# A change to a kernel

A Trainium2 kernel in raw Bass. Each change is traced through the code before it is run; then its result is given, and at the end why.

## The inputs

From the reference program:

~~~python
D_MODEL = 1024
BATCH = 1
SEQ = 1024
DEPTH = 1
HG_HEADS = 4
HG_DK = 128
HG_DV = 128
HG_WIDTH = HG_HEADS * HG_DK
HG_CHUNK = 64
DA_HEADS = 4
DA_HEAD = 64
DA_VDIM = 2 * DA_HEAD
DA_QK_WIDTH = DA_HEADS * 2 * DA_HEAD
DA_WIDTH = DA_HEADS * DA_VDIM
Q_BLOCK = 128
ROPE_THETA = 10000.0
N_GROUPS = 4
EXPERTS_PER_GROUP = 8
N_EXPERTS = N_GROUPS * EXPERTS_PER_GROUP
TOP_K = 2
D_FF_EXPERT = 512
MOE_BLOCK = 128
EPS = 1e-6
IN_COLS = 4 * HG_WIDTH + 2 * DA_QK_WIDTH + DA_WIDTH + 2 * D_MODEL
HEAD_DIM = 64
MIX_WIDTH = D_MODEL
A_HEADS = (MIX_WIDTH // 2) // HEAD_DIM
A_KV_HEADS = 2
A_GROUP = A_HEADS // A_KV_HEADS
B_HEADS = (MIX_WIDTH // 2) // HEAD_DIM
WINDOW = 128
BLOCK = 128
D_FF = 4 * D_MODEL
A_Q_W = A_HEADS * HEAD_DIM
A_KV_W = A_KV_HEADS * HEAD_DIM
B_W = B_HEADS * HEAD_DIM
IN_SPLITS = tuple(np.cumsum([A_Q_W, A_KV_W, A_KV_W, B_W, B_W, B_W]).tolist())
IN_WIDTH = A_Q_W + 2 * A_KV_W + 3 * B_W + B_HEADS
_drawn_inputs = setup_inputs
def setup_inputs(seed=0):
    out = dict(first_inputs(seed))
    for name, value in second_inputs(seed + 1).items():
        if name != "x":
            out[name + "_2"] = value
    return out
def setup_inputs(seed=0):
    import zlib
    import numpy as np
    out = dict(_drawn_inputs(seed))
    spreads = {}
    factors = {'hg_out_norm': 3.116,
     'b_router_group': 3.491,
     'attn_norm_g_2': 5.658,
     'q_norm_a_2': 8.0,
     'k_norm_a_2': 8.0,
     'sink_logits_2': 193.978,
     'q_norm_b_2': 8.0,
     'k_norm_b_2': 8.0,
     'mlp_norm_g_2': 3.506}
    for name, (base, spread) in spreads.items():
        noise = np.random.default_rng([zlib.crc32(name.encode()), seed]).standard_normal(out[name].shape)
        drawn = base * np.exp(spread * noise) if base else spread * noise
        out[name] = __import__('jax').numpy.asarray(drawn.astype(out[name].dtype))
    for name, factor in factors.items():
        out[name] = (out[name] * factor).astype(out[name].dtype)
    return out
~~~

## The kernel

This version passes the check below. Parts that the changes do not touch are left out, as marked.

~~~python
from contextlib import ExitStack
import math
import numpy as np
import concourse.bass as bass
import concourse.mybir as mybir
from concourse.alu_op_type import AluOpType as ALU
ACT = mybir.ActivationFunctionType
AX = mybir.AxisListType
F32, F32R, BF16, I32 = mybir.dt.float32, mybir.dt.float32r, mybir.dt.bfloat16, mybir.dt.int32
P = 128
S, D = 1024, 1024
NT, ND = S // P, D // P
# ... lines 13 to 17 left out
DA_H, DA_D = 4, 64
# ... lines 19 to 26 left out
HD, AH, AKV, BH = 64, 8, 2, 8
# ... lines 28 to 49 left out
    def at(self, name, kb, shape, dt=F32):
# ... lines 51 to 61 left out
        at = self.mem.at
# ... lines 63 to 73 left out
    def sem(self, name):
        self.nsem += 1
        self.sems.append(self.nc.alloc_semaphore(name=f"{name}_{self.nsem}"))
        return self.sems[-1]
# ... lines 78 to 87 left out
class FirstColumns:
    BETWEEN = 3
    def __init__(self, v, w, cols, gain, raw_kb, hi_kb, lo_kb, gain_kb, small_kb, ready, free, link_name):
        at, sem = v.mem.at, v.sem
# ... lines 92 to 97 left out
        self.hi_done, self.lo_done = sem("first_hi_done"), sem("first_lo_done")
# ... lines 99 to 109 left out
    def high(self, act, ks):
        for k in ks:
            act.wait_ge(self.landed[k // 4], 16)
            act.activation(self.hi[:, k, :], self.raw_of(k), ACT.Copy).then_inc(self.hi_done, 1)
    def low(self, dve, ks):
        for k in ks:
            dve.wait_ge(self.hi_done, k + 1)
            dve.tensor_tensor(self.lo[:, k, :], self.raw_of(k), self.hi[:, k, :].bitcast(F32), ALU.subtract).then_inc(self.lo_done, 1)
# ... lines 118 to 125 left out
    def act_high(self, act, t):
        for h in range(2):
            act.wait_ge(self.turned, 2 * t + h + 1)
            act.activation(self.part(self.v.act_hi, t, h), self.turned_part(t, h), ACT.Copy).then_inc(self.act_hi_done, 1)
# ... lines 130 to 159 left out
    def multiply(self, pe, t):
# ... lines 161 to 165 left out
        for k in range(ND):
            if t == 0:
                pe.wait_ge(self.lo_done, k + 1)
# ... lines 169 to 180 left out
class FirstOfInput(FirstColumns):
# ... lines 182 to 220 left out
    def vector(self, dve):
        _, then = chain(dve, self.link)
        self.norm(dve, then, 0, self.xs(0))
        self.low(dve, range(ND // 2))
        self.act_low(dve, 0)
        self.low(dve, range(ND // 2, ND))
# ... lines 227 to 239 left out
        at = v.mem.at
# ... lines 241 to 277 left out
        _, then = chain(dve, self.link)
# ... lines 279 to 295 left out
class Tile:
    def __init__(self, kind, parts, cols, act, k, first, last, b0=0):
        self.kind, self.parts, self.cols, self.act, self.k = kind, parts, cols, act, k
        self.first, self.last, self.b0 = first, last, b0
        self.after = None
        self.units = NT if kind == "nat" else 2 * (cols // P)
class Ring:
    def __init__(self, v):
        self.v = v
        self.landed = [v.sem(f"w_landed{i}") for i in range(RING)]
        self.hi_done, self.lo_done = v.sem("w_hi_done"), v.sem("w_lo_done")
    def load_first(self, sp, tiles):
        for i in range(RING):
            (ap, c0, c1), = tiles[i].parts
            sp.dma_start(self.v.w_raw[:, i, c0:c1], ap).then_inc(self.landed[i], 16)
    def high_first(self, act):
        for i in range(RING):
            act.wait_ge(self.landed[i], 16)
            act.activation(self.v.w_hi[:, i, :], self.v.w_raw[:, i, :], ACT.Copy).then_inc(self.hi_done, 1)
    def low_first(self, pool):
        for i in range(RING):
            pool.wait_ge(self.hi_done, i + 1)
            pool.tensor_tensor(self.v.w_lo[:, i, :], self.v.w_raw[:, i, :], self.v.w_hi[:, i, :].bitcast(F32), ALU.subtract).then_inc(self.lo_done, 1)
# ... lines 319 to 321 left out
class LastColumns:
    def __init__(self, v, w, gain, act, raw_kb, hi_kb, lo_kb, gain_kb, junk_kb, xs_kb, start, free, freed, xs=4, junk_dt=F32):
        at, sem = v.mem.at, v.sem
# ... lines 325 to 333 left out
        self.hi_done, self.lo_done = sem("last_hi_done"), sem("last_lo_done")
# ... lines 335 to 343 left out
    def high(self, act):
        for k in range(ND):
            act.wait_ge(self.landed[k // 4], 16)
            act.activation(self.hi[:, k, :], self.raw[:, k, :], ACT.Copy).then_inc(self.hi_done, 1)
    def low(self, pool):
        for k in range(ND):
            pool.wait_ge(self.hi_done, k + 1)
            pool.tensor_tensor(self.lo[:, k, :], self.raw[:, k, :], self.hi[:, k, :].bitcast(F32), ALU.subtract).then_inc(self.lo_done, 1)
    def multiply(self, pe, t):
# ... lines 353 to 359 left out
        for k in range(ND):
            if t == 0:
                pe.wait_ge(self.lo_done, k + 1)
# ... lines 363 to 403 left out
def dense_stage(v, tiles, dve_program, act_steps=None, act_after=None, sp_before=None, sp_steps=None, sems=None, prelude=None, tail=None, ring=None, head=None):
    nc, sem = v.nc, v.sem
    started = RING if ring else 0
    ring = ring or Ring(v)
    landed, hi_done, lo_done, used = ring.landed, ring.hi_done, ring.lo_done, sem("w_used")
# ... lines 409 to 411 left out
    with nc.Block() as block:
        @block.sync
        def _(sp):
            def load(sp, i):
                if i >= RING:
                    sp.wait_ge(lo_done, i - RING + 1)
                for ap, c0, c1 in turns[i][0].parts:
# ... lines 419 to 433 left out
        for i, (tile, units, n) in enumerate(turns):
            count[i % RING] += 16 * len(tile.parts)
# ... lines 436 to 442 left out
        def _(act):
            def high(act, i):
# ... lines 445 to 448 left out
                act.activation(v.w_hi[:, i % RING, :cols], v.w_raw[:, i % RING, :cols], ACT.Copy).then_inc(hi_done, 1)
# ... lines 450 to 463 left out
        def _(pool):
            def low(pool, i):
                cols = turns[i][0].cols
                pool.wait_ge(hi_done, i + 1)
                pool.tensor_tensor(v.w_lo[:, i % RING, :cols], v.w_raw[:, i % RING, :cols],
                                   v.w_hi[:, i % RING, :cols].bitcast(F32), ALU.subtract).then_inc(lo_done, 1)
            if head:
                head.gpsimd(pool)
            for i in range(started, len(turns)):
                low(pool, i)
# ... lines 474 to 485 left out
        def _(pe):
# ... lines 487 to 496 left out
            for i, (tile, units, n) in enumerate(turns):
                pe.wait_ge(lo_done, i + 1)
# ... lines 499 to 530 left out
class Heads:
    def __init__(self, v, name, dst, heads, at_kb):
        at, sem = v.mem.at, v.sem
        self.dst, self.h = dst, heads
        self.sq = at(name + "_sq", at_kb, [P, heads * HD])
        self.ss = at(name + "_ss", at_kb + 2, [P, NT, heads])
        self.rt = at(name + "_rt", at_kb + 2.25, [P, NT, heads])
        self.r = at(name + "_r", at_kb + 2.5, [P, NT, heads])
        self.tmp = at(name + "_tmp", at_kb + 2.75, [P, NT, heads])
# ... lines 540 to 578 left out
    at = v.mem.at
# ... lines 580 to 587 left out
GATE_BLOCKS, HG_BLOCKS = 2 * ND, ND
BLOCK_MM = 3 * ND
class GateColumns:
    def __init__(self, v):
        at, sem = v.mem.at, v.sem
# ... lines 593 to 599 left out
        self.hi_done, self.lo_done = sem("gate_hi_done"), sem("gate_lo_done")
        self.ready, self.read = sem("gate_ready"), sem("gate_read")
        self.stored = [sem(f"gate_stored{i}") for i in range(2)]
        self.drop_to = 2 * HG_BLOCKS + 12
    def raw_of(self, b):
        return (self.raw[b % 2] if b else self.raw_first)[:, :, :]
    def bank_of(self, n):
        if n < 2 * HG_BLOCKS:
            return (1, 5)[n % 2]
        return (7, 1)[n % 2] if n < self.drop_to else 7
    def read_before(self, n):
        same = [m for m in range(n) if self.bank_of(m) == self.bank_of(n) and (m < 2 * HG_BLOCKS) == (n < 2 * HG_BLOCKS)]
        return same[-1] + 1 if same else 0
    def load(self, sp, b):
        if b >= 2:
            sp.wait_ge(self.lo_done, b - 1)
        c = COL["gate_hg"] + b * P
        sp.dma_start(self.raw_of(b), self.v.d["w_in"][:, c:c + P].rearrange("(k p) c -> p k c", p=P)).then_inc(self.landed[b % 2], 16)
    def high(self, act, b):
# ... lines 619 to 621 left out
        act.activation(self.hi[b % 2][:, :, :], self.raw_of(b), ACT.Copy).then_inc(self.hi_done, 1)
    def low(self, pool, b):
        pool.wait_ge(self.hi_done, b + 1)
        pool.tensor_tensor(self.lo[b % 2][:, :, :], self.raw_of(b), self.hi[b % 2][:, :, :].bitcast(F32), ALU.subtract).then_inc(self.lo_done, 1)
    def matmuls(self, pe):
        v = self.v
        for n in range(2 * GATE_BLOCKS):
            b, half = divmod(n, 2)
            t = slice(half * N, half * N + N)
            pe.wait_ge(self.lo_done, b + 1)
# ... lines 632 to 644 left out
    def keep(self, act, n):
# ... lines 646 to 648 left out
        act.activation(self.staged[:, n % 2, :], self.v.bank[self.bank_of(n)][:, :], ACT.Copy).then_inc(self.read, 1)
# ... lines 650 to 653 left out
def project1_stage(v):
    nc, at, sem, d = v.nc, v.mem.at, v.sem, v.d
# ... lines 656 to 674 left out
    v.gates = GateColumns(v)
# ... lines 676 to 720 left out
    def dve_program(dve):
        done, then = chain(dve, link)
# ... lines 723 to 728 left out
        def norm(name, heads, gain, before, meanwhile=None):
            n = 8 * index[name]
            for t in range(NT) if n else ():
                dve.wait_ge(ready, n + t + 1)
                heads.take(dve, then, v.bank[t][:, :], t, free)
            dve.wait_ge(free, n + NT)
            for t in range(NT):
                heads.stat(dve, then, t)
            heads.mean(dve)
            heads.inverse(dve, then)
            for t in range(NT):
                heads.scale(dve, then, t, gains[:, gain, :])
                rotate(dve, done, then, heads.dst(t), cos[:, t, :], sin[:, t, :], rot, turned_in)
# ... lines 742 to 754 left out
def hgrn_stage(v):
    nc, at, sem, d = v.nc, v.mem.at, v.sem, v.d
    gates = v.gates
# ... lines 758 to 789 left out
    with nc.Block() as block:
        @block.sync
        def _(sp):
# ... lines 793 to 797 left out
            for b in range(HG_BLOCKS):
                gates.load(sp, b + 2)
                if b == HG_BLOCKS - 2:
# ... lines 801 to 805 left out
        def _(act):
# ... lines 807 to 817 left out
            def rows(h):
                for half in range(2):
# ... lines 820 to 823 left out
                    act.activation(k_rows[:, 4 * half:4 * half + 4, :],
                                   v.bank[0][:, :].rearrange("p (t c) -> p t c", t=4), ACT.Copy).then_inc(rows_done, 1)
# ... lines 826 to 880 left out
        def _(pool):
            pool.memset(scT[:, :, :, :], 0.0).then_inc(zero, 1)
            gates.low(pool, 0)
            gates.low(pool, 1)
            for h in range(HG_H):
                gates.low(pool, h + 2)
                pool.wait_ge(ops, 4 * h + 2)
                pool.dma_start(by_tile(v.hqT[:, h, :]), d["hog"][:, h * HG_D:(h + 1) * HG_D].rearrange("(t p) c -> p t c", p=P)).then_inc(hog_in[h], 16)
            gates.low(pool, 6)
            gates.low(pool, 7)
# ... lines 891 to 1001 left out
        def _(pe):
            v.gate_matmuls = gates.matmuls(pe)
            done = [0]
            def fill(n):
                for _ in range(n):
                    next(v.gate_matmuls)
                done[0] += n
            def chunk_rows(c):
                return slice(c % 2 * CHUNK, c % 2 * CHUNK + CHUNK)
            def out_of(c):
                return v.bank[6 + c // 8][chunk_rows(c), c // 2 % 4 * P:(c // 2 % 4 + 1) * P]
            for h in range(HG_H):
                hc = slice(h * P, (h + 1) * P)
                fill(FILL[h][0])
                pe.wait_ge(ops, 4 * h + 3)
                if h:
                    pe.wait_ge(scT_done, h)
                for c in range(NCH):
                    t = slice(c * CHUNK, (c + 1) * CHUNK)
                    mm = pe.matmul(v.bank[4][chunk_rows(c), c // 2 * CHUNK:(c // 2 + 1) * CHUNK],
                                   k_rel[:, t], q_rel[:, t], start=True, stop=True)
                mm.then_inc(scores, 1)
                pe.wait_ge(ops, 4 * h + 4)
                for half in range(2):
                    if h or half:
                        pe.wait_ge(rows_done, 2 * h + half)
                    for t in range(4):
                        tt = 4 * half + t
                        mm = pe.transpose(v.bank[0][:, t * P:(t + 1) * P], k_end[:, tt * P:(tt + 1) * P], v.ident[:, :])
                    mm.then_inc(tr_done, 1)
                for half in range(2):
                    fill(FILL[h][1 + half])
                    n = 2 * h + half
                    pe.wait_ge(rows_done, n + 1)
                    if n:
                        pe.wait_ge(state_done, 8 * n)
                    for c in range(8 * half, 8 * half + 8):
                        r = chunk_rows(c)
                        mm = pe.matmul(own_sum(c), k_rows[r, c // 2, :], v.hv[r, c // 2, hc], start=True, stop=True)
                    mm.then_inc(u_done, 1)
                pe.wait_ge(scT_done, h + 1)
                for half in range(2):
                    fill(FILL[h][3 + half])
                    if h:
                        pe.wait_ge(o_gated, 2 * h - 1 + half)
                    mine = range(8 * half, 8 * half + 8)
                    for tt in range(4 * half, 4 * half + 4):
                        pair = (2 * tt, 2 * tt + 1)
                        for c in pair:
                            r = chunk_rows(c)
                            pe.matmul(out_of(c), scT[r, h % 2, tt, :], v.hv[r, tt, hc], start=True, stop=(c == 0))
                        for c in pair:
                            if c:
                                pe.wait_ge(state_done, NCH * h + c)
                                mm = pe.matmul(out_of(c), q_dec[h % 2][:, c * CHUNK:(c + 1) * CHUNK], st[:, c - 1, :], start=False, stop=True)
                    mm.then_inc(o_done, 1)
            fill(2 * HG_BLOCKS * BLOCK_MM - done[0])
def split_scores(pe, v, pair, q_hi, k_hi, q_both, k_both, nk):
    for c0 in range(0, nk, N):
        c = slice(c0, min(c0 + N, nk))
        pe.matmul(pair[:, c], q_hi, k_hi[:, c], start=True, stop=False)
        mm = pe.matmul(pair[:, c], q_both, k_both[:, c], start=False, stop=(c.stop < nk))
    return pe.matmul(pair[:, nk - P:nk], v.ident_bf[:, :], v.mask_bf[:, :], start=False, stop=True)
def diff_attention_stage(v):
    nc, at, sem, d = v.nc, v.mem.at, v.sem, v.d
    gates = v.gates
    dv = at("dv_rows", FREE, [P, NT, DA_W])
    aT = at("aT", FREE + 16, [P, 2, S])
    q_at = (FREE + 24, FREE + 96)
    q_dup = [at(f"q_dup{i}", q_at[i], [P, 2, DA_H, P], F32R) for i in range(2)]
    q_lo = [at(f"q_lo{i}", q_at[i] + 4, [P, 2, DA_H, P], F32R) for i in range(2)]
    o = at("o_da", FREE + 32, [P, NT, DA_W])
    v.o_da = o
    k_both = at("k_both", FREE + 48, [P, 2, DA_H, S], F32R)
    probs = at("probs", FREE + 80, [P, 2, 2, S])
    small = FREE + 104
    lam = at("lam", small, [P, 4])
    nmax, sums, inv, coef = (at(n, small + 0.125 + 0.125 * i, [P, 4, 2]) for i, n in enumerate(("nmax", "sums", "inv", "coef")))
    ssum, root, itmp = (at(f"oda_{i}", small + 0.625 + 0.125 * i, [P, NT, DA_H]) for i in range(3))
    junk = at("junk", small + 1, [P, 2 * DA_D])
    v.da_rinv = at("da_rinv", CONST + 6, [P, NT, DA_H])
    v.out_gains = at("out_gains", CONST + 6.125, [P, 2])
# ... lines 1084 to 1090 stand in the diff
    turned_low, turned_high, low_read, high_read = sem("turned_low"), sem("turned_high"), sem("low_read"), sem("high_read")
    weighed, weigh_read, squared = sem("weighed"), sem("weigh_read"), sem("squared")
    sum_done, root_done = sem("sum_done"), sem("root_done")
    units = [(i, h) for i in range(NT) for h in range(DA_H)]
    n_units = len(units)
    highs = np.cumsum([0] + [int(i >= 4) for i, _ in units]).tolist()
    LOW, HIGH = v.bank[4], v.bank[5]
    SIDES = (1, 0)
    FIRST_FILL, FILL = 16, (20, 20, 18, 14, 9, 6, 4, 1)
    fills = [(FILL[i] // 2, FILL[i] - FILL[i] // 2) for i, _ in units]
    FIRST = 2 * HG_BLOCKS
    total = np.cumsum([FIRST_FILL] + [x for pair in fills for x in pair]).tolist()
    full_at = [next(j for j, n in enumerate(total) if n >= BLOCK_MM * (m + 1)) for m in range(FIRST)]
    parts = {(p, f): [FIRST + m for m in range(FIRST) if full_at[m] == 1 + 2 * p + f] for p in range(n_units) for f in range(2)}
    done_by = [parts[p, 0] + parts[p, 1] for p in range(n_units)]
    def half_rows(a):
        return slice(a * DA_D, (a + 1) * DA_D)
    def prepares(p):
        i, h = units[p]
        return i + 1 if h == 1 and i + 1 < NT else None
    with nc.Block() as block:
        @block.sync
        def _(sp):
            sp.dma_start(lam_in[:, :, :], d["da_lambda"].rearrange("(o a) c -> o a c", o=1).broadcast_to([P, 4, DA_D])).then_inc(lam_loaded, 16)
            with nc.allow_non_contiguous_dma("gains by partition"):
                sp.dma_start(v.out_gains[:, 0:1], d["hg_out_norm"].rearrange("o p -> p o")).then_inc(lam_loaded, 16)
                sp.dma_start(v.out_gains[:, 1:2], d["da_out_norm"].rearrange("o p -> p o")).then_inc(lam_loaded, 16)
            for t in range(NT):
                sp.dma_start(dv[:, t, :], d["dv"][t * P:(t + 1) * P, :]).then_inc(dv_in[t], 16)
            gates.load(sp, HG_BLOCKS + 2)
            for p, (i, h) in enumerate(units):
                t = i + 2 if h == 2 else 1
                if p == 0 or h == 2 and t < NT:
                    sp.wait_ge(tr_ready, 2 * t)
                    sp.dma_start(v.dq_rows[:, :], d["dq"][t * P:(t + 1) * P, :]).then_inc(v.rows_in, 16)
                    sp.dma_start(v.dk_rows[:, :], d["dk"][t * P:(t + 1) * P, :]).then_inc(v.rows_in, 16)
                for n in done_by[p]:
                    if n % 2 == 0 and n // 2 + 3 < GATE_BLOCKS:
                        gates.load(sp, n // 2 + 3)
                    gates.store(sp, n)
        def tile_of(x, t):
            return x[:, :, t * P:(t + 1) * P]
        def heads(bank, r):
            return bank[r, :].rearrange("p (h t) -> p h t", h=DA_H)
        def out_of(p):
            return v.bank[6][:, p % 2 * P:p % 2 * P + P]
        @block.scalar
        def _(act):
# ... lines 1139 to 1147 stand in the diff
                    act.activation(tile_of(k_both[r, a], t), heads(HIGH, r), ACT.Copy).then_inc(k_high, 1)
            def turn_out(p):
                act.wait_ge(turned_low, p + 1)
                if p >= 2:
                    act.wait_ge(weighed, p - 1)
                c = min((units[p][0] + 1) * P, N)
                act.activation(aT[:, p % 2, :c], LOW[:, :c], ACT.Copy).then_inc(low_read, 1)
            def out(p):
                i, h = units[p]
                act.wait_ge(weighed, p + 1)
                act.wait_ge(mixed, p + 1)
                if p == 0:
                    act.wait_ge(v.hg_kept, 16 * HG_H)
                if p:
                    act.wait_ge(squared, p)
                x, scale = out_of(p), inv[:, p % 4, 0:1]
                act.activation(junk[:, :], x, ACT.Square, scale=scale, accum_out=ssum[:, i, h:h + 1]).then_inc(squared, 1)
                act.activation(o[:, i, h * P:(h + 1) * P], x, ACT.Copy, scale=scale).then_inc(weigh_read, 1)
            def gate_columns(p, f):
                for n in parts[p, f]:
                    gates.keep(act, n)
                    if n % 2 and n // 2 + 2 < GATE_BLOCKS:
                        gates.high(act, n // 2 + 2)
            prepare(0)
            act.wait_ge(lam_dot, 1)
            act.activation(lam[:, 0:2], lam[:, 0:2], ACT.Exp).then_inc(lam_exp, 1)
            for p, (i, h) in enumerate(units):
                nk = (i + 1) * P
                for j, a in enumerate(SIDES):
                    act.wait_ge(maxed, 2 * p + j + 1)
                    if p >= 2:
                        act.wait_ge(mixed, p - 1)
                        if a == 0:
                            act.wait_ge(turned_low, p - 1)
                            if highs[p - 1]:
                                act.wait_ge(turned_high, highs[p - 1])
                    act.activation(probs[:, p % 2, a, :nk], v.pair[a][:, :nk], ACT.Exp, bias=nmax[:, p % 4, a:a + 1],
                                   accum_out=sums[:, p % 4, a:a + 1]).then_inc(exped, 1)
                    if a == SIDES[0]:
                        gate_columns(p, 0)
                if p >= 2:
                    turn_out(p - 2)
                if prepares(p):
                    prepare(prepares(p))
                gate_columns(p, 1)
                if p >= 3:
                    out(p - 3)
            turn_out(n_units - 2)
            out(n_units - 3)
            turn_out(n_units - 1)
            out(n_units - 2)
            out(n_units - 1)
            act.wait_ge(sum_done, 1)
            act.activation(root[:, :, :], ssum[:, :, :], ACT.Sqrt).then_inc(root_done, 1)
            for i in range(2):
                act.wait_ge(gates.stored[i], 16 * GATE_BLOCKS)
        @block.gpsimd
        def _(pool):
            for i in range(2):
# ... lines 1207 to 1219 stand in the diff
                dve.wait_ge(k_high, 2 * t + 2)
                for a in range(2):
                    r, other = half_rows(a), half_rows(1 - a)
                    dve.tensor_tensor(tile_of(k_both[other, a], t), heads(HIGH, r), tile_of(k_both[r, a], t).bitcast(F32), ALU.subtract).then_inc(k_low, 1)
            def mix(p):
                s, nk = p % 4, (units[p][0] + 1) * P
                dve.wait_ge(exped, 2 * p + 2)
                then(dve.reciprocal(inv[:, s, :], sums[:, s, :]))
                then(dve.scalar_tensor_tensor(out=coef[:, s, 0:1], in0=sums[:, s, 0:1], scalar=inv[:, s, 1:2], in1=lam[:, 3:4],
                                              op0=ALU.mult, op1=ALU.mult))
                a_ = probs[:, p % 2, 0, :nk]
                dve.scalar_tensor_tensor(out=a_, in0=probs[:, p % 2, 1, :nk], scalar=coef[:, s, 0:1],
                                         in1=a_, op0=ALU.mult, op1=ALU.add).then_inc(mixed, 1)
            def turn_out(p):
                nk = (units[p][0] + 1) * P
                if nk > N:
                    dve.wait_ge(turned_high, highs[p + 1])
                    if p >= 2:
                        dve.wait_ge(weighed, p - 1)
                    dve.tensor_copy(aT[:, p % 2, N:nk], HIGH[:, :nk - N]).then_inc(high_read, 1)
            dve.wait_ge(lam_loaded, 48)
            pairs = lam_in[:, :, :].rearrange("p (a b) c -> p a b c", b=2)
            then(dve.tensor_tensor(lam_pr[:, :, :], pairs[:, :, 0, :], pairs[:, :, 1, :], ALU.mult))
            then(dve.tensor_scalar(v.out_gains[:, 1:2], v.out_gains[:, 1:2], 1.0 - LAM_INIT, None, ALU.mult))
            dve.tensor_reduce(lam[:, 0:2], lam_pr[:, :, :], AX.X, ALU.add).then_inc(lam_dot, 1)
            prepare(0)
            dve.wait_ge(lam_exp, 1)
            then(dve.tensor_tensor(lam[:, 2:3], lam[:, 1:2], lam[:, 0:1], ALU.subtract))
            then(dve.tensor_scalar(lam[:, 3:4], lam[:, 2:3], -LAM_INIT, None, ALU.add))
            for p, (i, h) in enumerate(units):
                nk = (i + 1) * P
                for j, a in enumerate(SIDES):
                    dve.wait_ge(scored, 2 * p + j + 1)
                    dve.tensor_reduce(nmax[:, p % 4, a:a + 1], v.pair[a][:, :nk], AX.X, ALU.max, negate=True).then_inc(maxed, 1)
                if p >= 1:
                    mix(p - 1)
                if p >= 2:
                    turn_out(p - 2)
                if prepares(p):
                    prepare(prepares(p))
            mix(n_units - 1)
            turn_out(n_units - 2)
            turn_out(n_units - 1)
            dve.wait_ge(squared, n_units)
            dve.tensor_scalar(ssum[:, :, :], ssum[:, :, :], 1.0 / (2 * DA_D), EPS, ALU.mult, ALU.add).then_inc(sum_done, 1)
            dve.wait_ge(root_done, 1)
            inverse_root(dve, then, v.da_rinv[:, :, :], ssum[:, :, :], root[:, :, :], itmp[:, :, :])
        @block.tensor
        def _(pe):
            def fill(n):
                for _ in range(n):
                    next(v.gate_matmuls)
            def prepare(t):
                pe.wait_ge(v.rows_in, 32 * (t + 1))
                for bank, src in ((LOW, v.dq_rows), (HIGH, v.dk_rows)):
                    for h in range(DA_H):
                        mm = pe.transpose(bank[:, h * P:(h + 1) * P], src[:, h * P:(h + 1) * P], v.ident[:, :])
                    mm.then_inc(tr_ready, 1)
            def scores(p):
                i, h = units[p]
# ... lines 1280 to 1285 stand in the diff
                    pe.wait_ge(gates.read, gates.drop_to)
                for j, a in enumerate(SIDES):
                    if p:
                        pe.wait_ge(exped, 2 * (p - 1) + j + 1)
                    split_scores(pe, v, v.pair[a], q_dup[i % 2][:, a, h, :], k_both[:, a, h, :], q_lo[i % 2][:, a, h, :], k_both[:, a, h, :],
                                 (i + 1) * P).then_inc(scored, 1)
            def free_banks(p):
                if p >= 0:
                    pe.wait_ge(low_read, p + 1)
                    if highs[p + 1]:
                        pe.wait_ge(high_read, highs[p + 1])
            def turn(p):
                pe.wait_ge(mixed, p + 1)
                free_banks(p - 1)
                i = units[p][0]
                for j in range(i + 1):
                    bank, c = (LOW, HIGH)[j // 4], slice(j % 4 * P, (j % 4 + 1) * P)
                    mm = pe.transpose(bank[:, c], probs[:, p % 2, 0, j * P:(j + 1) * P], v.ident[:, :])
                    if j == min(i, 3):
                        mm.then_inc(turned_low, 1)
                if i >= 4:
                    mm.then_inc(turned_high, 1)
            def weigh(p):
                i, h = units[p]
                free_banks(p)
                if p:
                    pe.wait_ge(weigh_read, p)
                if h == 0:
                    pe.wait_ge(dv_in[i], 16)
                for j in range(i + 1):
                    mm = pe.matmul(out_of(p), aT[:, p % 2, j * P:(j + 1) * P], dv[:, j, h * P:(h + 1) * P],
                                   start=(j == 0), stop=(j == i))
                mm.then_inc(weighed, 1)
            prepare(0)
            fill(FIRST_FILL)
            for p in range(n_units):
                scores(p)
                fill(fills[p][0])
                t = prepares(p - 1) if p else None
                if t:
                    pe.wait_ge(q_low, 2 * t + 2)
                    pe.wait_ge(k_low, 2 * t + 2)
                if p >= 2:
                    turn(p - 2)
                if prepares(p):
                    free_banks(p - 2)
                    prepare(prepares(p))
                fill(fills[p][1])
                if p >= 3:
                    weigh(p - 3)
            turn(n_units - 2)
            weigh(n_units - 3)
            turn(n_units - 1)
            weigh(n_units - 2)
            weigh(n_units - 1)
def turn_rows(v, chunk, order=None, load=None, gains=None, scale=None):
    nc, sem = v.nc, v.sem
    order = order or [(t, h) for t in range(NT) for h in range(2)]
    turned, hi_done, lo_done = sem("turned"), sem("hi_done"), sem("lo_done")
    rows_in = [sem(f"turn_rows_in{t}") for t in range(NT)] if load else None
    scaled, link = sem("turn_scaled"), sem("turn_link")
    def part(x, n):
        t, h = order[n]
        return x[:, 4 * h:4 * h + 4, t * P:(t + 1) * P]
    def bank(n):
        return v.bank[n % 8].rearrange("p (c t) -> p c t", c=4)
    def sync(sp):
        if load:
            for t in range(NT):
                load(sp, t).then_inc(rows_in[t], 16)
    def scalar(act):
        for n in range(2 * NT):
            act.wait_ge(turned, n + 1)
            g = {} if gains is None else {"scale": gains[:, order[n][1]:order[n][1] + 1]}
            act.activation(part(v.act_hi, n), bank(n), ACT.Copy, **g).then_inc(hi_done, 1)
    def vector(dve):
        if scale:
            for t in range(2):
                scale(dve, t).then_inc(scaled, 1)
        for n in range(2 * NT):
# ... lines 1366 to 1369 left out
            if gains is None:
                dve.tensor_tensor(part(v.act_lo, n), bank(n), hi, ALU.subtract).then_inc(lo_done, 1)
            else:
                g = order[n][1]
                dve.scalar_tensor_tensor(out=part(v.act_lo, n), in0=bank(n), scalar=gains[:, g:g + 1], in1=hi,
                                         op0=ALU.mult, op1=ALU.subtract).then_inc(lo_done, 1)
    def tensor(pe):
        for n in range(2 * NT):
            t, h = order[n]
            if n >= 8:
                pe.wait_ge(lo_done, n - 7)
# ... lines 1381 to 1387 left out
    return Prelude(sync, scalar, vector, tensor, [(hi_done, 2 * NT), (lo_done, 2 * NT)])
def branch_stage(v):
    nc, at, sem, d = v.nc, v.mem.at, v.sem, v.d
# ... lines 1391 to 1426 left out
    def hi_part(g):
        def run(act_):
            for u in range(4):
                i = 4 * g + u
                act_.wait_ge(m_done, i + 1)
                act_.activation(v.mix_hi[:, 2 * g + u % 2, u // 2 * N:u // 2 * N + N], m[:, i % 2, :], ACT.Copy).then_inc(hi_done, 1)
# ... lines 1433 to 1436 left out
    def dve_program(dve):
        done, then = chain(dve, link)
        for g in range(D // W):
            for side in range(2):
                for u in range(4):
# ... lines 1442 to 1448 left out
                    if i >= 2:
                        dve.wait_ge(lo_done, i - 1)
# ... lines 1451 to 1453 left out
                    if i:
                        low(dve, i - 1)
        low(dve, 4 * (D // W) - 1)
# ... lines 1457 to 1461 left out
    lo_done = sem("mix_lo_done")
    for k in range(ND):
        tiles[n_branch + k].after = (lo_done, 4 * (k // 2) + 2 + k % 2 + 1)
    def load_x(sp):
        sp.wait_ge(lo_done, 4 * (D // W))
        sp.dma_start(v.xres[:, :, :], d["x"].rearrange("(t p) c -> p t c", p=P)).then_inc(x_in, 16)
    sp_steps[n_branch + ND - 1] = [load_x]
    def low(dve, i):
        g, u = i // 4, i % 4
        dve.wait_ge(hi_done, i + 1)
        c, t = 2 * g + u % 2, slice(u // 2 * N, u // 2 * N + N)
        dve.tensor_tensor(v.mix_lo[:, c, t], m[:, i % 2, :], v.mix_hi[:, c, t].bitcast(F32), ALU.subtract).then_inc(lo_done, 1)
# ... lines 1474 to 1485 left out
def router_rows(v, last):
    at, sem, d = v.mem.at, v.sem, v.d
# ... lines 1488 to 1498 left out
    def sync(sp):
# ... lines 1500 to 1507 left out
        sp.wait_ge(last.lo_done, ND)
# ... lines 1509 to 1518 left out
    def scalar(act):
        def evacuate(t):
            for h in range(2):
# ... lines 1522 to 1524 left out
                act.activation(xT[:, t % 2, 4 * h:4 * h + 4, :], v.bank[last.turn_bank(t, h)].rearrange("p (c t) -> p c t", c=4),
                               ACT.Copy).then_inc(xT_done, 1)
# ... lines 1527 to 1532 left out
    def gpsimd(pool):
        last.low(pool)
    def vector(dve):
        _, then = chain(dve, link)
# ... lines 1537 to 1574 left out
    at, sem = v.mem.at, v.sem
# ... lines 1576 to 1589 left out
    nc, at, sem, d = v.nc, v.mem.at, v.sem, v.d
# ... lines 1591 to 1604 left out
    before = at("before", f + 57, [P, NT + 1, NE])
# ... lines 1606 to 1752 left out
def experts_stage(v):
    nc, at, sem, d = v.nc, v.mem.at, v.sem, v.d
# ... lines 1755 to 1774 left out
    hi_done, lo_done, w_used = sem("w_hi_done"), sem("w_lo_done"), sem("w_used")
# ... lines 1776 to 1782 left out
    with nc.Block(no_gpsimd_drain=True) as block:
        @block.sync
        def _(sp):
# ... lines 1786 to 1790 left out
            def block_loads(i, p, more):
                b = 2 * i + p
                e = expert(bass.ds(b, 1))
                for c in (6, 7):
                    sp.wait_ge(lo_done, PAIR * i + 6 * p + c - TILES + 1)
                    load(e, c, "w2")
                e = expert(bass.ds(b + 1, 1))
                for c in (8, 9):
                    sp.wait_ge(lo_done, PAIR * i + 6 * p + c - TILES + 1)
                    load(e, c, "w3")
                if more:
                    e = expert(bass.ds(b + 2, 1))
                    for c in (10, 11):
                        sp.wait_ge(lo_done, PAIR * i + 6 * p + c - TILES + 1)
# ... lines 1805 to 1810 left out
            for c in (10, 11):
                sp.wait_ge(lo_done, PAIR * n_loops + c - TILES + 1)
# ... lines 1813 to 1854 left out
        def _(act):
            n_loops = loops(act)
            def high(i, c):
# ... lines 1858 to 1860 left out
                act.activation(hi[c % SLOTS][:, :], raw[c % TILES][:, :], ACT.Copy).then_inc(hi_done, 1)
            def x_high(p, count):
                for h in range(2):
                    act.wait_ge(x_turned, count + h + 1)
                    act.activation(xT[p][0][:, 4 * h:4 * h + 4, :], b_x[h].rearrange("p (k t) -> p k t", t=P), ACT.Copy).then_inc(x_hi, 1)
# ... lines 1866 to 1868 left out
            def h_high(b):
                act.wait_ge(h_turned, b + 1)
                act.activation(hidT[0][:, :, :], b_hT[:, :].rearrange("p (k t) -> p k t", t=P), ACT.Copy).then_inc(hidT_hi, 1)
            def y_copy(p, i, n_used):
                act.wait_ge(w_used, n_used)
                act.wait_ge(y_out[p], 16 * i + 16)
                for h in range(2):
                    act.activation(y[p][:, h * N:(h + 1) * N], b_y[h][:, :], ACT.Copy).then_inc(y_read, 1)
# ... lines 1877 to 1889 left out
            for c in range(2):
                act.wait_ge(landed[c], 16)
                act.activation(hi[c][:, :], raw[c][:, :], ACT.Copy).then_inc(hi_done, 1)
            x_high(0, 0)
            for c in range(2, 4):
                act.wait_ge(landed[c], 16)
                act.activation(hi[c][:, :], raw[c][:, :], ACT.Copy).then_inc(hi_done, 1)
            act.wait_ge(w_used, 1)
            act.wait_ge(landed[4], 16)
            act.activation(hi[0][:, :], raw[4][:, :], ACT.Copy).then_inc(hi_done, 1)
# ... lines 1900 to 1913 left out
        def _(dve):
            n_loops = loops(dve)
            def low(i, c):
                dve.wait_ge(hi_done, PAIR * i + c + 1)
                dve.tensor_tensor(lo[c % SLOTS][:, :], raw[c % TILES][:, :], hi[c % SLOTS][:, :].bitcast(F32), ALU.subtract).then_inc(lo_done, 1)
# ... lines 1919 to 1931 left out
            def plain_block(i, p, more):
                b, c = 2 * i + p, 6 * p
                low(i, c + 5)
                low(i, c + 6)
                times(b, PAIR * i + c + 4)
                low(i, c + 7)
                h_low(b)
                low(i, c + 8)
                low(i, c + 9)
                low(i, c + 10)
# ... lines 1942 to 1945 left out
            for c in range(2):
                low(0, c)
            x_low(0, 0)
            for c in range(2, 4):
                low(0, c)
            low(0, 4)
# ... lines 1952 to 1958 left out
            low(n_loops, 11)
            h_low(b)
            dve.wait_ge(w_used, PAIR * n_loops + 12)
            head.low(dve, range(ND))
        @block.tensor
        def _(pe):
# ... lines 1965 to 1975 left out
            def up(i, c, p, bank):
                half = c % 2
                pe.wait_ge(lo_done, PAIR * i + c + 1)
# ... lines 1979 to 1988 left out
            def down(i, c):
                half = c % 2
                pe.wait_ge(lo_done, PAIR * i + c + 1)
# ... lines 1992 to 2040 left out
    at = v.mem.at
# ... lines 2042 to 2055 left out
def project2_stage(v):
    nc, at, sem, d = v.nc, v.mem.at, v.sem, v.d
# ... lines 2058 to 2068 left out
    def heads_of(name, dst, heads):
        return Heads(v, name, dst, heads, CONST + 4)
    plain = "p (h d) -> p h d"
    heads = {"kva": heads_of("ka", lambda t: v.kvf[:, t, 0:AKV * HD].rearrange(plain, d=HD), AKV),
# ... lines 2073 to 2098 left out
    for name, h in heads.items():
        steps.setdefault(8 * index[name] + (4 if name == "kva" else 6), []).append(h.root)
    def keep_qa(act, t):
        return act.activation(v.qa[:, t, :].rearrange("p (a g d) -> p g a d", g=AKV, d=HD), v.bank[t % 2].rearrange("p (g a d) -> p g a d", g=AKV, d=HD),
                              ACT.Copy)
    head.copy = keep_qa
    def dve_program(dve):
        done, then = chain(dve, link)
# ... lines 2107 to 2110 left out
        for t in range(NT):
            heads["qa"].stat(dve, then, t)
        heads["qa"].mean(dve)
# ... lines 2114 to 2124 left out
        then(dve.scalar_tensor_tensor(out=dif[:, :, :], in0=u[:, :, :], scalar=-1.0, in1=e[:, :, :], op0=ALU.add, op1=ALU.subtract))
# ... lines 2126 to 2130 left out
        for i, name in ((1, "qa"), (0, "kva"), (2, "qb"), (3, "kb")):
            h, g = heads[name], index[name]
# ... lines 2133 to 2177 left out
def attention2_stage(v):
    nc, at, sem, d = v.nc, v.mem.at, v.sem, v.d
# ... lines 2180 to 2191 left out
    HALF = AH // AKV
# ... lines 2193 to 2207 left out
    n_units = len(units)
# ... lines 2209 to 2211 left out
    LOW, HIGH = v.bank[4], v.bank[5]
# ... lines 2213 to 2215 left out
        before = min(7, starts[t] - starts[t - 1])
# ... lines 2217 to 2224 left out
    def prepares(p):
        return at_unit.get(p)
    def staged(t, step):
        return (LOW, HIGH) if t or step == 2 else ((v.bank[1], v.bank[3]), (v.bank[6], v.bank[7]))[step]
# ... lines 2229 to 2239 left out
    with nc.Block() as block:
# ... lines 2241 to 2244 left out
        def _(act):
            def prepare(t, step):
                for b, bank in enumerate(staged(t, step)):
                    act.wait_ge(tr_ready, turned_upto(t, step) + b + 1)
                    heads = slice(4 * b, 4 * b + 4)
                    if step == 0:
                        moves = ((q_hi[t % 2][0:BAUG, heads, :], bank, slice(0, BAUG)), (q_both[t % 2][TOP, heads, :], bank, TOP))
                    elif step == 1:
                        moves = ((k_hi[0:BAUG, heads, tile(t)], bank, slice(0, BAUG)), (k_both[BOTTOM, heads, tile(t)], bank, TOP))
# ... lines 2254 to 2257 left out
                    for dst, src, r in moves:
                        act.activation(dst, blocks(src, r), ACT.Copy).then_inc(prep_act, 1)
            def turn_out(p):
# ... lines 2261 to 2264 left out
                act.activation(aT[:, p % 2, :c], LOW[:, :c], ACT.Copy).then_inc(low_read, 1)
# ... lines 2266 to 2268 left out
            for p, u in enumerate(units):
# ... lines 2270 to 2286 left out
                if prepares(p):
                    prepare(*prepares(p))
            for p in (n_units - 2, n_units - 1):
                turn_out(p)
        @block.vector
        def _(dve):
            done, then = chain(dve, link)
            def prepare(t, step):
                for b, bank in enumerate(staged(t, step)):
                    heads = slice(4 * b, 4 * b + 4)
                    if step < 2:
                        dve.wait_ge(prep_act, prepared(t, step)[0] - 2 + 2 * b)
                    if step == 0:
                        lo, hi = q_both[t % 2][BOTTOM, heads, :], q_both[t % 2][TOP, heads, :]
                    elif step == 1:
                        lo, hi = k_both[TOP, heads, tile(t)], k_hi[TOP, heads, tile(t)]
# ... lines 2303 to 2347 left out
            for p, u in enumerate(units):
# ... lines 2349 to 2372 left out
                if prepares(p):
                    prepare(*prepares(p))
                if p >= 3:
                    out(p - 3)
            turn_out(n_units - 2)
            out(n_units - 3)
            turn_out(n_units - 1)
            out(n_units - 2)
            out(n_units - 1)
        @block.tensor
        def _(pe):
# ... lines 2384 to 2386 left out
            def prepare(t, step):
                for b, bank in enumerate(staged(t, step)):
                    if step < 2:
                        src, n = (v.qb, v.kb)[step], BAUG
                        parts = [src[:, t, 4 * b + a, :] for a in range(4)]
                    elif b == 0:
                        n, parts = P, [v.qa[:, t, a * P:(a + 1) * P] for a in range(HALF)]
                    else:
                        n, parts = P, [v.kvf[:, t, 0:P]]
                    for a, x in enumerate(parts):
# ... lines 2397 to 2427 left out
            def turn(p):
# ... lines 2429 to 2431 left out
                for c in range(0, u.width, P):
                    bank = (LOW, HIGH)[c // N]
# ... lines 2434 to 2453 left out
            for p in range(n_units):
# ... lines 2455 to 2462 left out
                in_banks = prepares(p - 1) or in_banks
# ... lines 2464 to 2468 left out
                if prepares(p):
                    free_banks(p - 2)
                    prepare(*prepares(p))
                if p >= 3:
                    weigh(p - 3)
            turn(n_units - 2)
            weigh(n_units - 3)
            turn(n_units - 1)
            weigh(n_units - 2)
            weigh(n_units - 1)
def output2_stage(v):
    sem, d = v.sem, v.d
# ... lines 2481 to 2497 left out
class Rounds:
# ... lines 2499 to 2505 left out
        at, sem, d = v.mem.at, v.sem, v.d
# ... lines 2507 to 2608 left out
    def b_high(self, act, q):
# ... lines 2610 to 2616 left out
        act.activation(self.b[q % self.RING][:, :, 0, :], self.b_source(q), ACT.Copy).then_inc(self.b_hi, 1)
    def a_high(self, act, q):
# ... lines 2619 to 2629 left out
        act.activation(self.a[q % self.RING][:, :, 0, :], self.a_source(q), ACT.Copy).then_inc(self.a_hi, 1)
# ... lines 2631 to 2671 left out
def mlp_rows(v, last, ready):
    sem = v.sem
# ... lines 2674 to 2684 left out
    def scalar(act):
        def copy(t):
            for h in range(2):
                act.wait_ge(last.turned, 2 * t + h + 1)
                act.activation(part(w.x, t, h), bank(t, h), ACT.Copy).then_inc(made, 1)
        last.high(act)
        for t in range(NT):
# ... lines 2692 to 2694 left out
            if t == 4:
                act.wait_ge(last.lo_done, ND)
# ... lines 2697 to 2703 left out
    def gpsimd(pool):
        last.low(pool)
    def vector(dve):
        _, then = chain(dve, sem("dve_link"))
        for t in range(NT):
            last.add(dve, t)
            last.norm(dve, then, t)
            if t == 5:
                dve.wait_ge(last.lo_done, ND)
# ... lines 2713 to 2725 left out
def mlp_stage(v):
# ... lines 2727 to 2732 left out
        at = 2 * p + 4 - (w.up(r) and p >= 5)
# ... lines 2734 to 2740 left out
    with nc.Block() as block:
# ... lines 2742 to 2762 left out
        def _(act):
            def copy(g):
# ... lines 2765 to 2768 left out
                for h in range(2):
                    act.wait_ge(w.ready, 4 * g + 2 * h + 2)
                    dst = hidden(w.C[p], h) if w.up(r) else w.total(p, h)
                    act.activation(dst, w.banks(g, h), ACT.Copy).then_inc(w.copied, 1)
# ... lines 2773 to 3014 left out
~~~

## The check

Each version is built for the chip and then run in the instruction-level simulator with its race detector on. The run must end, and the outputs must be finite and agree with the reference within bounds. A version can fail by a data race, a semaphore race, a deadlock, NaN or inf, wrong values, a read of memory that it has not written, or a refusal by the build. The simulator fills memory that was never written with NaN and refuses most reads of bytes that still belong to an earlier tile. The race detector takes semaphore waits and drains, with what follows from them, as order. Queue order serves between TensorE's matmuls and transposes, except in the row-tile case below; on another engine it does not order a compute instruction's write after an earlier compute instruction's read, whatever the distance. It also counts as data races, when nothing orders them, two engines on one PSUM bank and 32-partition quadrant, reads included; two matmuls from different row tiles of one tiling mode into one bank and quadrant; and two Pool instructions in which different Q7 cores both read or both write the same 16 partitions, the cores being counted from each operand's start partition. A wait on an engine's compute instruction covers its earlier compute instructions. Most reads of SBUF or PSUM bytes last written under another tensor's name are refused, padding included.

## Change 1, to the kernel above

~~~diff
--- before.py
+++ after.py
@@ -1084,7 +1084,7 @@
     lam_in = at("lam_in", FREE + 106, [P, 4, DA_D])
     lam_pr = at("lam_pr", CONST + 6.25, [P, 2, DA_D])
     link, lam_loaded, lam_dot, lam_exp = sem("dve_link"), sem("lam_loaded"), sem("lam_dot"), sem("lam_exp")
-    q_zero = sem("q_lo_zero")
+    q_zero, q_twice = sem("q_lo_zero"), sem("q_twice")
     tr_ready, q_split, k_high, q_low, k_low = sem("tr_ready"), sem("q_hi"), sem("k_hi"), sem("q_lo"), sem("k_lo")
     dv_in = [sem(f"dv_in{t}") for t in range(NT)]
     scored, maxed, exped, mixed = sem("scored"), sem("maxed"), sem("exped"), sem("mixed")
@@ -1139,9 +1139,8 @@
             def prepare(t):
                 act.wait_ge(tr_ready, 2 * t + 1)
                 for a in range(2):
-                    r, other = half_rows(a), half_rows(1 - a)
+                    r = half_rows(a)
                     act.activation(q_dup[t % 2][r, a, :, :], heads(LOW, r), ACT.Copy).then_inc(q_split, 1)
-                    act.activation(q_dup[t % 2][other, a, :, :], heads(LOW, r), ACT.Copy).then_inc(q_split, 1)
                 act.wait_ge(tr_ready, 2 * t + 2)
                 for a in range(2):
                     r = half_rows(a)
@@ -1207,13 +1206,28 @@
                 for a in range(2):
                     pool.memset(q_lo[i][half_rows(1 - a), a, :, :].bitcast(F32), 0.0).then_inc(q_zero, 1)
                     pool.wait_ge(q_zero, 2 * i + a + 1)
-            for b in range(HG_BLOCKS, GATE_BLOCKS):
+            def twice(t):
+                for a in range(2):
+                    r, other = half_rows(a), half_rows(1 - a)
+                    pool.wait_ge(q_split, 2 * t + a + 1)
+                    pool.tensor_copy(q_dup[t % 2][other, a, :, :], q_dup[t % 2][r, a, :, :].bitcast(F32)).then_inc(q_twice, 1)
+            def lows(p, f):
+                for n in parts[p, f]:
+                    if n % 2 and n // 2 + 2 < GATE_BLOCKS:
+                        gates.low(pool, n // 2 + 2)
+            twice(0)
+            for b in range(HG_BLOCKS, HG_BLOCKS + 2):
                 gates.low(pool, b)
+            for p in range(n_units):
+                lows(p, 0)
+                if prepares(p):
+                    twice(prepares(p))
+                lows(p, 1)
         @block.vector
         def _(dve):
             done, then = chain(dve, link)
             def prepare(t):
-                dve.wait_ge(q_split, 4 * t + 4)
+                dve.wait_ge(q_split, 2 * t + 2)
                 for a in range(2):
                     r = half_rows(a)
                     dve.tensor_tensor(q_lo[t % 2][r, a, :, :], heads(LOW, r), q_dup[t % 2][r, a, :, :].bitcast(F32), ALU.subtract).then_inc(q_low, 1)
@@ -1280,6 +1294,7 @@
                 if h == 0:
                     pe.wait_ge(q_low, 2 * i + 2)
                     pe.wait_ge(k_low, 2 * i + 2)
+                    pe.wait_ge(q_twice, 2 * i + 2)
                 if h == 0 and i < 2:
                     pe.wait_ge(q_zero, 2 * i + 2)
                 if i == 4 and h == 0:
~~~

### Trace

1. The hunks in order.
- Hunk 1 adds the semaphore `q_twice`.
- Hunk 2 removes ScalarE's copy into `q_dup[t % 2][other, a]`; `q_split` now rises by 2 per tile instead of 4; `LOW` (bank 4) is read twice instead of four times.
- Hunk 3 adds Pool's `twice(t)`, a `tensor_copy` from `q_dup[t % 2][r, a]` to `q_dup[t % 2][other, a]` that increments `q_twice`. The `gates.low` calls for blocks 8 to 15 are spread over the unit loop. VectorE's wait becomes `q_split >= 2t + 2`.
- Hunk 4 makes TensorE wait for `q_twice >= 2i + 2` at `h == 0`.

2. Counts. ScalarE's `prepare(t)` brings `q_split` to 2t+1 after a=0 and 2t+2 after a=1. `prepares(p)` gives t=1 at p=1, t=4 at p=13 and t=7 at p=25.
- `twice(0)` waits for 1, then 2; `twice(7)` waits for 15, then 16.
- VectorE waits for 2 at t=0 and 16 at t=7.
- `q_twice` reaches 2t+2 after `twice(t)`; `scores` waits for 2 at i=0 and 16 at i=7.
Each semaphore has one incrementing engine and every wait value is reached.

3. Removed block. Hunk 2 drops one activation and no wait. The reads of `LOW` are still followed by VectorE's `q_low`, which TensorE awaits before `turn(p - 2)` reuses the bank. VectorE reads `LOW` only after both ScalarE copies, so bank 4 has one engine at a time.

4. Operand legality. Both operands of the copy lie in SBUF (`at(...)`), so Pool touches no PSUM. The source is bitcast to F32 and the output is F32R, shape [64, 4, 128]. The declaration of `gates.lo`, Pool's other computed output, is left out. Start partitions are 0 and 64 and differ between source and destination. The Trainium skill does not say whether the build accepts that or the F32R output on GpSimd; no refusal follows from the printed lines.

5. Who writes what the copy reads? `q_dup[t % 2][r, a]` is written under the same name by ScalarE, and `pool.wait_ge(q_split, 2 * t + a + 1)` orders that. The value is already rounded to F32R, so the copy reproduces what the removed activation wrote. VectorE reads `[r, a]` too, which is read against read in SBUF. All four (half, a) pieces are written before `scores`.

6. Write after read on the slot: can `twice(t)` overwrite `q_dup[t % 2]` while the scores of tile t-2 still read it? Take t=2, p=5. TensorE issues `prepare(2)` after `scores(3)`, the last reader of slot 0, and increments `tr_ready` on a transpose. The Trainium skill, "PSUM — Partial Sum Buffer", states that matmuls start and complete in program order. ScalarE waits for `tr_ready >= 5`, and Pool waits for `q_split`. The chain orders the overwrite after the reads.

7. Neighbours on Pool inside `twice(t)`.
- a=0 reads partitions 0–63 of column block 0 and writes partitions 64–127 of block 0.
- a=1 reads partitions 64–127 of block 1 and writes partitions 0–63 of block 1.
The only wait between them is on `q_split`, which ScalarE increments. Nothing waits on `q_twice` on Pool, so the two copies are unordered. The Trainium skill, "GPSIMD Engine Reference", warns that consecutive Pool instructions are no barrier between Q7 cores.

Do different cores both read, or both write, the same 16 partitions? The two reads cover 0–63 and 64–127, which are disjoint. The two writes cover 64–127 and 0–63, also disjoint. The bytes differ by column block. This pair alone does not meet the rule.

8. The neighbour before `twice(0)`. The memsets of `q_lo` each end in `pool.wait_ge(q_zero, 2 * i + a + 1)`, so all four have completed. That side is closed.

9. The neighbour after `twice(0)` is `gates.low(pool, 8)`: `pool.wait_ge(self.hi_done, b + 1)`, then a `tensor_tensor` over `self.lo[b % 2][:, :, :]`, `raw_of(b)` and `hi`. The load `rearrange("(k p) c -> p k c", p=P)` makes `raw` 128 partitions wide, so the instruction spans partitions 0–127 from start 0, and core k serves 16k to 16k+15.
- The copy with a=1 reads 64–127 from start partition 64, so by the check's counting cores 0–3 read them. `gates.low` reads 64–127 with cores 4–7.
- The copy with a=0 writes 64–127 with cores 0–3, while `gates.low` writes them with cores 4–7.
Different cores both read, and both write, the same 16 partitions.

10. Does any wait order that pair? `gates.low(pool, 8)` waits for `hi_done >= 9`, the ScalarE `high(8)`. To order the copies it would have to follow a wait on `q_twice`. That semaphore is new in this change, and its only waiter is TensorE in `scores`. In this stage ScalarE's `gate_columns` calls `high(n // 2 + 2)` with n ≥ 16, so blocks 10 to 15 only. Blocks 8 and 9 are therefore copied elsewhere, before the unit loop: TensorE's `fill(FIRST_FILL)` needs `lo_done >= 9` before `scores(0)`. So `high(8)` precedes any `q_twice` wait and cannot carry it. No drain lies between them either. The copies of `twice(0)` and `gates.low(pool, 8)` are unordered on every schedule.

11. The same pattern later. At p=1, `twice(1)` can follow a `lows(p, 0)` or `gates.low(pool, 9)` and precede `lows(1, 1)`. The totals run 16, 26, 36, 46, 56, so m=0 (24 matmuls) falls in `parts[0, 0]` and m=1 (48) in `parts[1, 1]`, which is n=17. That gives `gates.low(pool, 10)` right behind `twice(1)`. It waits on `high(10)`, which ScalarE issues after its own `prepare(1)`, with no wait on `q_twice >= 4`. This is a second instance.

12. Deadlock. `lows` uses the same condition and position as ScalarE's `gate_columns`: f=0, then `prepare`, then f=1. Odd n from 17 to 27 give blocks 10 to 15, so `lo_done` still reaches 16 in order. `twice(0)` needs only ScalarE's `prepare(0)`, which needs TensorE's first `prepare(0)`, ahead of `fill(FIRST_FILL)`. In the unit loop Pool follows ScalarE's order, and no cycle forms. No space is added.

13. Weighing. Counts, slot reuse, values and progress all close. A build refusal of the partition-shifted copy does not follow from the printed lines. The fault certain on every schedule is steps 9–10: the copies of `twice(0)`, whose operands start at partition 64, against the full-width `gates.low(pool, 8)`, with no wait between them. The forecast is a data race under the Q7-core rule, met at the start of the differential attention stage.

Verdict before the run: it fails with a data race (chance of passing: 14 in 100).

### Result

The version failed with a data race.

~~~text
RaceCondition: Serialization hazard (Pool instruction with Q7 core 0 reading SBUF partitions 64-79 then Pool instruction with Q7 core 4 reading SBUF partitions 64-79): the earlier instruction is Pool instruction #76 and engine Pool is only synchronized with Pool instructions through #74 when the current instruction issues; two Q7 cores both reading, or both writing, the same 16 SBUF partitions at the same time can corrupt data and hang the Pool engine (seen on trn2 hardware). Make the Pool engine wait for the earlier instruction's completion before it issues the current one.
Earlier instruction:
I-4847 :  PL TensorCopy wait:S[q_hi_87]>=2 out=[dt.float32r@q_dup0_74_4127_set+512:[[1024, 64], [1, 512]]] in=[dt.float32@q_dup0_74_4127_set+66048:[[1024, 64], [1, 512]]]  update:S[q_twice_85]++1
Current instruction:
I-4849 :  PL TensorTensor wait:S[gate_hi_done_18]>=9 out=[dt.float32r@gate_lo0_39_110_set:[[1024, 128], [1, 1024]]] in=[dt.float32@gate_raw0_34_105_set:[[1024, 128], [1, 1024]], dt.float32@gate_hi0_37_108_set:[[1024, 128], [1, 1024]]] op=AluOpType.subtract  update:S[gate_lo_done_19]++1
~~~

## Trying a fix

Steps 9 and 10 found this. Instruction #76 is the a=1 copy of `twice(0)` (`q_hi_87` >= 2, start partition 64, core 0); the current one is `gates.low(pool, 8)` (`gate_hi_done_18` >= 9), whose core 4 reads 64-79. Pool needs completion waits in both directions.

~~~diff
--- before.py
+++ after.py
@@ -1212,11 +1212,14 @@
                     pool.wait_ge(q_split, 2 * t + a + 1)
                     pool.tensor_copy(q_dup[t % 2][other, a, :, :], q_dup[t % 2][r, a, :, :].bitcast(F32)).then_inc(q_twice, 1)
+                pool.wait_ge(q_twice, 2 * t + 2)
             def lows(p, f):
                 for n in parts[p, f]:
                     if n % 2 and n // 2 + 2 < GATE_BLOCKS:
                         gates.low(pool, n // 2 + 2)
+                        pool.wait_ge(gates.lo_done, n // 2 + 3)
             twice(0)
             for b in range(HG_BLOCKS, HG_BLOCKS + 2):
                 gates.low(pool, b)
+                pool.wait_ge(gates.lo_done, b + 1)
             for p in range(n_units):
                 lows(p, 0)
~~~

After `twice(t)`, `q_twice` stands at 2t+2, and block b leaves `gates.lo_done` at b+1, which is n // 2 + 3 in `lows`. Each wait follows its own producer on Pool, so it adds no cycle, and later increments come after it. Both directions between shifted copies and full-width subtractions are closed. The two copies inside `twice` touch disjoint partitions per side. A hidden fault in the sparser `q_split` counts or in left-out lines remains possible, but none follows from the printed ones. Chance of passing: 88 in 100.

The patched version passed the check.

The run confirms that the hazard is gone in simulation; the patched version was not run on a chip. The patch cures the fault and keeps the change, giving up overlap between Pool's copies and the `gates.low` calls next to them. The wait after `gates.low(pool, 8)` adds order that is not needed, since the one after block 9 covers it. The `gates.lo_done` waits for the reverse order were not tested alone.

## Why change 1 failed

The rule comes from the message and the check: two Q7 cores that both read, or both write, the same 16 partitions need a completion wait or an explicit drain between their instructions, whatever the tensors. Before the change Pool's only printed operands at partition 64 in this stage were those of the memsets, and each of these was followed by `pool.wait_ge(q_zero, 2 * i + a + 1)`. The message reports corruption and hangs seen on trn2.

The trace in hindsight. The forecast was right, and steps 9 and 10 decided it. One statement is false on recount: step 1 has the `gates.low` calls for blocks 8 to 15 spread over the unit loop, but `range(HG_BLOCKS, HG_BLOCKS + 2)` keeps blocks 8 and 9 ahead of it and only 10 to 15 are spread, as steps 11 and 12 use it. Step 9 inferred the 128-partition width from the load's `rearrange`; step 10 inferred from `gate_columns` and `fill(FIRST_FILL)` where `high(8)` stands, as its call is in left-out lines. The message confirms the width and the wait. Step 4's doubt is settled: the build accepted the partition-shifted F32R copy, and the patched version keeps it. Step 11's second instance, `gates.low(pool, 10)` behind `twice(1)`, was not reached by the failing run; the patched version closes it with the wait for `q_twice` at `2 * t + 2`, placed after both copies.

To carry over. When a change adds or moves a Pool instruction, or shifts an operand's start partition, compare its core-to-partition mapping with that of the Pool instructions before and after it, even on unrelated tensors. Where different cores both read, or both write, the same 16 partitions, look for order from the earlier instruction's completion to the later one's issue: a wait on Pool for the semaphore of the earlier one or of a Pool compute instruction after it, a chain of waits through another engine, or a drain.
